# A change to a kernel

A Trainium2 kernel in Tile. Each change is traced through the code before it is run; then its result is given, and at the end why.

## The inputs

From the reference program:

~~~python
D_MODEL = 2048
BATCH = 1
SEQ = 512
DEPTH = 1
MEM_LEN = 256
DA_HEADS = 4
DA_HEAD_DIM = 128
DA_V_DIM = 2 * DA_HEAD_DIM
RET_HEADS = 4
RET_QK_DIM = 128
RET_V_DIM = 256
MIX_WIDTH = DA_HEADS * DA_V_DIM + RET_HEADS * RET_V_DIM
COL_SIZES = (
    DA_HEADS * 2 * DA_HEAD_DIM,
    DA_HEADS * 2 * DA_HEAD_DIM,
    DA_HEADS * DA_V_DIM,
    RET_HEADS * RET_QK_DIM,
    RET_HEADS * RET_QK_DIM,
    RET_HEADS * RET_V_DIM,
    RET_HEADS * RET_V_DIM,
)
IN_COLS = sum(COL_SIZES)
XATTN_HEADS = 4
XATTN_HEAD_DIM = D_MODEL // XATTN_HEADS
D_FF = ((8 * D_MODEL + 3 * 256 - 1) // (3 * 256)) * 256
BLOCK = 128
CHUNK = 128
NORM_EPS = 1e-6
NEG_INF = -1e30
kernel_name = "hybrid_diffattn_retention_block"
_drawn_inputs = setup_inputs
def setup_inputs(seed: int = 0) -> dict:
    key = jax.random.key(seed)
    ks = jax.random.split(key, 24)
    f32 = jnp.float32
    def w(k, shape, fan_in):
        return jax.random.normal(k, shape, f32) * fan_in ** -0.5
    def gain(k, shape):
        return 1.0 + 0.02 * jax.random.normal(k, shape, f32)
    return {
        "x": jax.random.normal(ks[0], (BATCH, SEQ, D_MODEL), f32),
        "mem": jax.random.normal(ks[1], (BATCH, MEM_LEN, D_MODEL), f32),
        "norm_mix_g": gain(ks[2], (DEPTH, D_MODEL)),
        "w_in": w(ks[3], (DEPTH, D_MODEL, IN_COLS), D_MODEL),
        "lambda_q1": 0.1 * jax.random.normal(ks[4], (DEPTH, DA_HEAD_DIM), f32),
        "lambda_k1": 0.1 * jax.random.normal(ks[5], (DEPTH, DA_HEAD_DIM), f32),
        "lambda_q2": 0.1 * jax.random.normal(ks[6], (DEPTH, DA_HEAD_DIM), f32),
        "lambda_k2": 0.1 * jax.random.normal(ks[7], (DEPTH, DA_HEAD_DIM), f32),
        "da_subln_g": gain(ks[8], (DEPTH, DA_V_DIM)),
        "w_o": w(ks[9], (DEPTH, MIX_WIDTH, D_MODEL), MIX_WIDTH),
        "norm_x_g": gain(ks[10], (DEPTH, D_MODEL)),
        "norm_mem_g": gain(ks[11], (DEPTH, D_MODEL)),
        "w_xq": w(ks[12], (DEPTH, D_MODEL, D_MODEL), D_MODEL),
        "w_xk": w(ks[13], (DEPTH, D_MODEL, D_MODEL), D_MODEL),
        "w_xv": w(ks[14], (DEPTH, D_MODEL, D_MODEL), D_MODEL),
        "w_xo": w(ks[15], (DEPTH, D_MODEL, D_MODEL), D_MODEL),
        "norm_ffn_g": gain(ks[16], (DEPTH, D_MODEL)),
        "w_gate": w(ks[17], (DEPTH, D_MODEL, D_FF), D_MODEL),
        "w_up": w(ks[18], (DEPTH, D_MODEL, D_FF), D_MODEL),
        "w_down": w(ks[19], (DEPTH, D_FF, D_MODEL), D_FF),
        "norm_f_g": gain(ks[20], (D_MODEL,)),
    }
def setup_inputs(seed=0):
    import zlib
    import numpy as np
    out = dict(_drawn_inputs(seed))
    spreads = {}
    factors = {'lambda_q1': 6.996,
     'da_subln_g': 5.815,
     'norm_x_g': 8.0,
     'norm_mem_g': 8.0,
     'norm_ffn_g': 4.615,
     'norm_f_g': 2.872}
    for name, (base, spread) in spreads.items():
        noise = np.random.default_rng([zlib.crc32(name.encode()), seed]).standard_normal(out[name].shape)
        drawn = base * np.exp(spread * noise) if base else spread * noise
        out[name] = __import__('jax').numpy.asarray(drawn.astype(out[name].dtype))
    for name, factor in factors.items():
        out[name] = (out[name] * factor).astype(out[name].dtype)
    return out
~~~

## The kernel

This version passes the check below.

~~~python
import math
from contextlib import ExitStack
import numpy as np
import concourse.bass as bass
import concourse.tile as tile
from concourse import mybir
from concourse.masks import make_identity
from concourse._compat import with_exitstack
F32 = mybir.dt.float32
F32R = mybir.dt.float32r
I32 = mybir.dt.int32
AF = mybir.ActivationFunctionType
ALU = mybir.AluOpType
AX = mybir.AxisListType
PSUM = bass.MemoryType.PSUM
DRAM = bass.MemoryType.DRAM
P = 128
D = 2048
KT = D // P
T = 512
NT = T // P
MEM = 256
MT = MEM // P
HEADS = 4
DFF = 5632
NB = DFF // 512
EPS = 1e-6
LAM_INIT = 0.8 - 0.6 * math.exp(-0.3 * 0)
C_DQ, C_DK, C_DV, C_RQ, C_RK, C_RV, C_RG = 0, 1024, 2048, 3072, 3584, 4096, 5120
SM = 128 ** -0.5
SX = 512 ** -0.5
LOADS_AHEAD = 5
SPLITS_AHEAD = 2
G_MIX, G_X, G_FFN, G_SUB, G_LAM = 0, 16, 32, 48, 50
NG = 54
def alibi_table():
    slopes = (2.0 ** (-8.0 * np.arange(1, HEADS + 1) / HEADS)).astype(np.float32)
    q = np.arange(P)[:, None]
    u = np.arange(T)[None, :]
    dist = q + (T - P) - u
    out = np.where(dist[None] >= 0, -slopes[:, None, None].astype(np.float64) * dist[None], -1e30)
    return (out / SM).astype(np.float32)
def decay_table():
    lg = np.log(1.0 - 2.0 ** (-5.0 - np.arange(HEADS))).astype(np.float32).astype(np.float64)
    j = np.arange(P)[:, None]
    t = np.arange(-P, T)[None, :]
    e = t - j
    out = np.where(e[None] >= 0, np.exp(lg[:, None, None] * np.maximum(e, 0)[None]), 0.0)
    return (out * SM).astype(np.float32)
@with_exitstack
def hybrid_block_kernel(ctx, tc, x, mem, norm_mix_g, w_in, lq1, lk1, lq2, lk2, subln_g, w_o, norm_x_g,
                        norm_mem_g, w_xq, w_xk, w_xv, w_xo, norm_ffn_g, w_gate, w_up, w_down, norm_f_g,
                        alibi, decay, out):
    nc = tc.nc
    x, mem, w_in, w_o = x[0], mem[0], w_in[0], w_o[0]
    w_xq, w_xk, w_xv, w_xo = w_xq[0], w_xk[0], w_xv[0], w_xo[0]
    w_gate, w_up, w_down, out = w_gate[0], w_up[0], w_down[0], out[0]
    ctx.enter_context(tc.manual_schedule())
    const = ctx.enter_context(tc.tile_pool(name="const", bufs=1))
    res = ctx.enter_context(tc.tile_pool(name="res", bufs=1))
    wp = ctx.enter_context(tc.tile_pool(name="wp", bufs=1))
    dram = ctx.enter_context(tc.tile_pool(name="dram", bufs=1, space=DRAM))
    ps_acc = ctx.enter_context(tc.tile_pool(name="ps_acc", bufs=4, space=PSUM))
    ps_aux = ctx.enter_context(tc.tile_pool(name="ps_aux", bufs=4, space=PSUM))
    def acc(name="acc"):
        return ps_acc.tile([P, 512], F32, tag="acc", name=name)
    def aux(name="aux"):
        return ps_aux.tile([P, 512], F32, tag="aux", name=name)
    phase = ExitStack()
    mp = phase.enter_context(tc.tile_pool(name="mp", bufs=1))
    ident = const.tile([P, P], F32, name="ident")
    make_identity(nc, ident)
    ones = const.tile([P, P], F32, name="ones")
    nc.vector.memset(ones, 1.0)
    gmrow = mp.tile([KT, P], F32, name="gmrow")
    nc.scalar.dma_start(out=gmrow, in_=norm_mem_g[0].rearrange("(k p) -> k p", p=P))
    grow = mp.tile([NG, P], F32, name="grow")
    for at, g in ((G_MIX, norm_mix_g), (G_X, norm_x_g), (G_FFN, norm_ffn_g)):
        nc.gpsimd.dma_start(out=grow[at:at + KT, :], in_=g[0].rearrange("(k p) -> k p", p=P))
    nc.gpsimd.dma_start(out=grow[G_SUB:G_SUB + 2, :], in_=subln_g[0].rearrange("(k p) -> k p", p=P))
    for n, v in enumerate((lq1, lk1, lq2, lk2)):
        nc.gpsimd.dma_start(out=grow[G_LAM + n:G_LAM + n + 1, :], in_=v)
    gm_ps = aux("gm_ps")
    nc.tensor.transpose(gm_ps[:, :KT], gmrow, ident[:KT, :KT])
    gm = const.tile([P, KT], F32, name="gm")
    nc.vector.tensor_copy(gm, gm_ps[:, :KT])
    gc = const.tile([P, NG], F32, name="gc")
    lam2 = const.tile([P, 2], F32, name="lam2")
    elam = const.tile([P, 2], F32, name="elam")
    lam = const.tile([P, 1], F32, name="lam")
    gsub = const.tile([P, 2], F32, name="gsub")
    def gains():
        g_ps = aux("g_ps")
        nc.tensor.transpose(g_ps[:, :NG], grow, ident[:NG, :NG])
        nc.vector.tensor_copy(gc, g_ps[:, :NG])
        for n in range(2):
            a = G_LAM + 2 * n
            nc.vector.tensor_tensor(out=lam2[:, n:n + 1], in0=gc[:, a:a + 1], in1=gc[:, a + 1:a + 2], op=ALU.mult)
        nc.vector.tensor_scalar(out=gsub, in0=gc[:, G_SUB:G_SUB + 2], scalar1=float(1.0 - LAM_INIT), scalar2=None,
                                op0=ALU.mult)
        yield
        l_ps = aux("l_ps")
        nc.tensor.matmul(l_ps[:, :2], ones, lam2, start=True, stop=True)
        nc.scalar.activation(elam, l_ps[:, :2], AF.Exp)
        nc.vector.scalar_tensor_tensor(out=lam, in0=elam[:, 0:1], scalar=float(LAM_INIT), in1=elam[:, 1:2],
                                       op0=ALU.add, op1=ALU.subtract)
    def tmp():
        return wp.tile([P, T], F32, tag="tmp", name="tmp", bufs=2)
    def split(hi, lo, src, scale=None):
        if scale is None:
            nc.scalar.copy(hi, src)
            nc.vector.tensor_tensor(out=lo, in0=src, in1=hi.bitcast(F32), op=ALU.subtract)
        else:
            nc.scalar.activation(hi, src, AF.Copy, scale=scale)
            nc.vector.scalar_tensor_tensor(out=lo, in0=src, scalar=scale, in1=hi.bitcast(F32),
                                           op0=ALU.mult, op1=ALU.subtract)
    def mm3(out_ap, lhs, rhs, first, last):
        (lh, ll), (rh, rl) = lhs, rhs
        nc.tensor.matmul(out_ap, lh, rh, start=first, stop=False)
        nc.tensor.matmul(out_ap, lh, rl, start=False, stop=False)
        nc.tensor.matmul(out_ap, ll, rh, start=False, stop=last)
    def rsqrt(dst, ss, n, pool):
        w = dst.shape[-1]
        v = pool.tile([P, w], F32, tag="rs_v", name="rs_v")
        nh = pool.tile([P, w], F32, tag="rs_h", name="rs_h")
        y = pool.tile([P, w], I32, tag="rs_y", name="rs_y")
        t = pool.tile([P, w], F32, tag="rs_t", name="rs_t")
        nc.vector.tensor_scalar(out=v, in0=ss, scalar1=1.0 / n, scalar2=EPS, op0=ALU.mult, op1=ALU.add)
        nc.vector.tensor_scalar(out=y, in0=v.bitcast(I32), scalar1=-0.5, scalar2=1597463007.0,
                                op0=ALU.mult, op1=ALU.add)
        nc.vector.tensor_scalar(out=nh, in0=v, scalar1=-0.5, scalar2=None, op0=ALU.mult)
        yf = y.bitcast(F32)
        for it in range(3):
            nc.vector.tensor_tensor(out=t, in0=yf, in1=yf, op=ALU.mult)
            nc.vector.tensor_tensor(out=t, in0=t, in1=nh, op=ALU.mult)
            nc.vector.scalar_tensor_tensor(out=dst if it == 2 else yf, in0=t, scalar=1.5, in1=yf,
                                           op0=ALU.add, op1=ALU.mult)
    def across(dst, cols, pool):
        b_ps = aux("b_ps")
        n = cols.shape[-1]
        for t in range(n):
            dg = pool.tile([P, P], F32, tag="diag", name="diag", bufs=2)
            nc.vector.tensor_scalar(out=dg, in0=ident, scalar1=cols[:, t:t + 1], scalar2=None, op0=ALU.mult)
            nc.tensor.matmul(b_ps[:, t * P:(t + 1) * P], ones, dg, start=True, stop=True)
        nc.vector.tensor_copy(dst, b_ps[:, :n * P])
    def token_sums(dst, sq):
        s_ps = aux("s_ps")
        n = dst.shape[-1]
        for t in range(n):
            nc.tensor.matmul(s_ps[:, t:t + 1], sq[:, t * P:(t + 1) * P], ones[:, 0:1], start=True, stop=True)
        nc.vector.tensor_copy(dst, s_ps[:, :n])
    plan = []
    raws, halves, side = {}, {}, []
    count = {"load": 0, "split": 0, "acc": 0}
    def load(i):
        raw = wp.tile([P, 1024], F32, tag="raw", name="raw", bufs=4)
        raws[i] = raw
        for view, src in plan[i]["src"](raw):
            nc.sync.dma_start(out=view, in_=src)
    def halve(i):
        raw = raws.pop(i)
        hi = wp.tile([P, 1024], F32R, tag="hi", name="hi", bufs=3)
        lo = wp.tile([P, 1024], F32R, tag="lo", name="lo", bufs=3)
        split(hi, lo, raw)
        halves[i] = (hi, lo)
    def step_side():
        for g in list(side):
            if next(g, "end") == "end":
                side.remove(g)
    def drain():
        while side:
            step_side()
    def load_more(upto):
        while count["load"] < min(upto, len(plan)):
            load(count["load"])
            count["load"] += 1
    def split_more(upto):
        while count["split"] < min(upto, len(plan)):
            halve(count["split"])
            count["split"] += 1
    def run_plan():
        for i, c in enumerate(plan):
            for f in c["early"]:
                f()
            load_more(i + LOADS_AHEAD)
            split_more(i + SPLITS_AHEAD)
            for f in c["before"]:
                f()
            c["use"](*halves.pop(i))
            if c["evac"] is not None:
                c["evac"]()
            step_side()
            if c["hook"] is not None:
                side.append(c["hook"]())
    def add(src, use, evac, hook):
        plan.append({"src": src, "use": use, "evac": evac, "hook": hook, "early": [], "before": []})
    def cols_chunk(w, k0, nk, *pieces):
        width = sum(n for _, n in pieces)
        def srcs(raw):
            v = raw.rearrange("p (k n) -> p k n", k=nk)
            at = 0
            for c0, n in pieces:
                yield v[:, :, at:at + n], w[k0:k0 + nk * P, c0:c0 + n].rearrange("(k p) n -> p k n", p=P)
                at += n
        assert nk * width == 1024
        return srcs
    def order(nk, nbanks, last):
        return [(a, b) for a in range(nbanks if last else nk) for b in range(nk if last else nbanks)]
    def feature_major(w, pieces, nk_total, rhs_of, n_moving, finish, hook=None, row0=0, bank=acc):
        width = sum(n for _, n in pieces)
        nk = 1024 // width
        nout = width // P
        banks = {}
        for k0 in range(0, nk_total, nk):
            last = k0 + nk >= nk_total
            def use(hi, lo, k0=k0, last=last):
                rhs = [rhs_of(k0 + kk) for kk in range(nk)]
                for a, b in order(nk, nout, last):
                    kk, o = (b, a) if last else (a, b)
                    if k0 == 0 and kk == 0:
                        banks[o] = bank(name="fm")
                    c = kk * width + o * P
                    mm3(banks[o][:, :n_moving], (hi[:, c:c + P], lo[:, c:c + P]), rhs[kk],
                        k0 + kk == 0, k0 + kk == nk_total - 1)
            add(cols_chunk(w, row0 + k0 * P, nk, *pieces), use,
                (lambda: [finish(o, banks[o]) for o in range(nout)]) if last else None, hook if last else None)
    def token_major(w, pieces, nk_total, lhs_of, ntok, finish, hook=None, row0=0):
        width = sum(n for _, n in pieces)
        nk = 1024 // width
        banks = {}
        for k0 in range(0, nk_total, nk):
            last = k0 + nk >= nk_total
            def use(hi, lo, k0=k0, last=last):
                for a, b in order(nk, ntok, last):
                    kk, t = (b, a) if last else (a, b)
                    if k0 == 0 and kk == 0:
                        banks[t] = acc(name="tm")
                    c = kk * width
                    mm3(banks[t][:, :width], lhs_of(k0 + kk, t), (hi[:, c:c + width], lo[:, c:c + width]),
                        k0 + kk == 0, k0 + kk == nk_total - 1)
            add(cols_chunk(w, row0 + k0 * P, nk, *pieces), use,
                (lambda: [finish(t, banks[t]) for t in range(ntok)]) if last else None, hook if last else None)
    xT = [res.tile([P, T], F32, name=f"xT{k}") for k in range(KT)]
    ah = [res.tile([P, T], F32R, name=f"ah{k}") for k in range(KT)]
    al = [res.tile([P, T], F32R, name=f"al{k}") for k in range(KT)]
    ssq = const.tile([P, T], F32, name="ssq")
    rx = const.tile([P, NT], F32, name="rx")
    xk_d = dram.tile([HEADS * P, 4 * MEM], F32, name="xk_d")
    h_d = dram.tile([HEADS * MEM, D], F32, name="h_d")
    def act_rhs(k):
        return ah[k], al[k]
    def act_lhs(k, t):
        return ah[k][:, t * P:(t + 1) * P], al[k][:, t * P:(t + 1) * P]
    mh = [mp.tile([P, MEM], F32R, name=f"mh{k}") for k in range(KT)]
    ml = [mp.tile([P, MEM], F32R, name=f"ml{k}") for k in range(KT)]
    ss_m = mp.tile([P, MT, 4], F32, name="ss_m")
    rm = mp.tile([P, MT], F32, name="rm")
    rm_bc = mp.tile([P, MEM], F32, name="rm_bc")
    def load_mem(g):
        for t in range(MT):
            nc.sync.dma_start(out=xT[MT * g + t], in_=mem[t * P:(t + 1) * P, g * 512:(g + 1) * 512])
    def turn_mem(k0):
        m_ps = aux("m_ps")
        for k2 in range(2):
            for t in range(MT):
                c = (k0 + k2) % 4 * P
                nc.tensor.transpose(m_ps[:, (k2 * MT + t) * P:(k2 * MT + t + 1) * P],
                                    xT[MT * (k0 // 4) + t][:, c:c + P], ident)
        for k2 in range(2):
            k = k0 + k2
            split(mh[k], ml[k], m_ps[:, k2 * MEM:(k2 + 1) * MEM], gm[:, k:k + 1])
    def start():
        load_mem(0)
        load_more(2)
        load_mem(1)
        load_more(4)
        load_mem(2)
        load_mem(3)
        turn_mem(0)
        split_more(1)
    def mem_stats():
        for g in range(4):
            for t in range(MT):
                junk = tmp()
                nc.scalar.activation(junk, xT[MT * g + t], AF.Square, accum_out=ss_m[:, t, g:g + 1])
            yield
        sm2 = mp.tile([P, MT], F32, name="sm2")
        nc.vector.tensor_reduce(out=sm2, in_=ss_m, op=ALU.add, axis=AX.X)
        rsqrt(rm, sm2, D, mp)
        yield
        across(rm_bc, rm, mp)
        yield
    def mem_rhs(k):
        return mh[k], ml[k]
    xv = {}
    def plan_memory(h):
        def fin_v(o, ps):
            if o == 0:
                xv[h] = (mp.tile([P, 4, MEM], F32R, tag="xvh", name="xvh", bufs=1),
                         mp.tile([P, 4, MEM], F32R, tag="xvl", name="xvl", bufs=1))
            split(xv[h][0][:, o, :], xv[h][1][:, o, :], ps[:, :MEM])
        def fin_k(o, ps):
            kst = mp.tile([P, MEM], F32, tag="kst", name="kst", bufs=2)
            nc.vector.tensor_tensor(out=kst, in0=ps[:, :MEM], in1=rm_bc, op=ALU.mult)
            nc.sync.dma_start(out=xk_d[h * P:(h + 1) * P, o * MEM:(o + 1) * MEM], in_=kst)
        feature_major(w_xv, [(h * 512, 512)], KT, mem_rhs, MEM, fin_v)
        feature_major(w_xk, [(h * 512, 512)], KT, mem_rhs, MEM, fin_k)
        for c0 in range(0, D, 512):
            def fin_h(t, ps, c0=c0):
                hst = mp.tile([P, 512], F32, tag="hst", name="hst", bufs=3)
                nc.scalar.activation(hst, ps, AF.Copy, scale=rm[:, t:t + 1])
                r0 = h * MEM + t * P
                nc.scalar.dma_start(out=h_d[r0:r0 + P, c0:c0 + 512], in_=hst)
            def lhs(k, t):
                return xv[h][0][:, k, t * P:(t + 1) * P], xv[h][1][:, k, t * P:(t + 1) * P]
            token_major(w_xo, [(c0, 512)], 4, lhs, MT, fin_h, row0=h * 512)
    ss_x = mp.tile([P, NT, 8], F32, name="ss_x")
    def prepare_x():
        yield from mem_stats()
        yield from gains()
        stages = {}
        def fetch(g):
            stages[g] = mp.tile([P, NT, 256], F32, tag="stage", name="x_st", bufs=2)
            nc.sync.dma_start(out=stages[g], in_=x[:, g * 256:(g + 1) * 256].rearrange("(t p) c -> p t c", p=P))
        fetch(0)
        yield
        yield
        for g in range(8):
            st = stages.pop(g)
            if g < 7:
                fetch(g + 1)
            banks = []
            for kk in range(2):
                t_ps = aux("xt_ps")
                for t in range(NT):
                    nc.tensor.transpose(t_ps[:, t * P:(t + 1) * P], st[:, t, kk * P:(kk + 1) * P], ident)
                banks.append(t_ps)
                yield
                nc.vector.tensor_copy(xT[g * 2 + kk], banks[kk])
            for t in range(NT):
                junk = tmp()
                nc.scalar.activation(junk[:, :256], st[:, t, :], AF.Square, accum_out=ss_x[:, t, g:g + 1])
                if t % 2:
                    yield
        sx4 = mp.tile([P, NT], F32, name="sx4")
        nc.vector.tensor_reduce(out=sx4, in_=ss_x, op=ALU.add, axis=AX.X)
        rsqrt(rx, sx4, D, mp)
        yield
        r_bc = mp.tile([P, T], F32, name="r_bc")
        across(r_bc, rx, mp)
        yield
        for k in range(KT):
            xn = tmp()
            nc.vector.tensor_tensor(out=xn, in0=xT[k], in1=r_bc, op=ALU.mult)
            yield
            split(ah[k], al[k], xn, gc[:, G_MIX + k:G_MIX + k + 1])
            yield
    live = {}
    pool = {}
    def half_pair(tag, shape, bufs=1):
        return (pool[0].tile(shape, F32R, tag=tag + "h", name=tag + "h", bufs=bufs),
                pool[0].tile(shape, F32R, tag=tag + "l", name=tag + "l", bufs=bufs))
    def sub(pair, *idx):
        return pair[0][idx], pair[1][idx]
    def plan_values(h):
        def fin_v(t, ps):
            if t == 0:
                live["v", h] = half_pair("v", [P, NT, 256])
            split(*sub(live["v", h], slice(None), t), ps[:, :256])
        def fin_vg(t, ps):
            fin_v(t, ps)
            if t == 0:
                live["g", h] = pool[0].tile([P, NT, 256], F32, tag="gate", name="gate", bufs=1)
            nc.scalar.activation(live["g", h][:, t, :], ps[:, 256:], AF.Silu)
        if h < 4:
            token_major(w_in, [(C_DV + h * 256, 256)], KT, act_lhs, NT, fin_v)
        else:
            r = h - 4
            token_major(w_in, [(C_RV + r * 256, 256), (C_RG + r * 256, 256)], KT, act_lhs, NT, fin_vg)
    def plan_qk(h):
        def fin_diff(o, ps):
            if o == 0:
                live["qk", h] = half_pair("qk", [P, 4, T])
            split(*sub(live["qk", h], slice(None), o), ps)
        if h < 4:
            feature_major(w_in, [(C_DQ + h * 256, 256), (C_DK + h * 256, 256)], KT, act_rhs, T, fin_diff,
                          hook=lambda: diff_head(h))
        else:
            r = h - 4
            feature_major(w_in, [(C_RQ + r * P, P), (C_RK + r * P, P)], KT, act_rhs, T, fin_diff,
                          hook=lambda: ret_head(h))
    def head_norm(om, ss):
        rs = pool[0].tile([P, NT], F32, tag="rs", name="rs", bufs=1)
        rsqrt(rs, ss, 256, pool[0])
        return rs
    def to_mixed(h, om, scale):
        mx = half_pair("mx", [P, 2, T])
        live["mx", h] = mx
        banks = []
        for e in range(2):
            t_ps = aux("mx_ps")
            for t in range(NT):
                nc.tensor.transpose(t_ps[:, t * P:(t + 1) * P], om[:, t, e * P:(e + 1) * P], ident)
            banks.append(t_ps)
        yield
        for e in range(2):
            split(mx[0][:, e, :], mx[1][:, e, :], banks[e], scale(e))
    def diff_head(h):
        qk = live["qk", h]
        tab = pool[0].tile([P, 640], F32, tag="tab", name="tab", bufs=1)
        nc.sync.dma_start(out=tab[:, :T], in_=alibi[h])
        om = pool[0].tile([P, NT, 256], F32, tag="om", name="om", bufs=1)
        ss = pool[0].tile([P, NT], F32, tag="ss", name="ss", bufs=1)
        stage = {}
        def scores(i):
            nk = max(256, (i + 1) * P)
            banks = []
            for c in range(2):
                s_ps = aux("s_ps")
                mm3(s_ps[:, :nk], sub(qk, slice(None), c, slice(i * P, (i + 1) * P)),
                    sub(qk, slice(None), 2 + c, slice(0, nk)), True, True)
                banks.append(s_ps)
            stage["s", i] = banks
        def exps(i):
            n = (i + 1) * P
            e = pool[0].tile([P, 2, (P, 2 * P, T, T)[i]], F32, tag=("e3", "e1", "gate", "e3")[i], name="e", bufs=1)
            st = pool[0].tile([P, 8], F32, tag="st", name="st", bufs=4)
            for c in range(2):
                nc.vector.tensor_tensor_reduce(out=e[:, c, :n], in0=stage["s", i][c][:, :n], in1=tab[:, T - n:T],
                                               op0=ALU.add, op1=ALU.max, scale=SM, scalar=-3e38,
                                               accum_out=st[:, c:c + 1])
            nc.vector.tensor_scalar(out=st[:, 2:4], in0=st[:, 0:2], scalar1=-1.0, scalar2=None, op0=ALU.mult)
            for c in range(2):
                nc.scalar.activation(e[:, c, :n], e[:, c, :n], AF.Exp, bias=st[:, 2 + c:3 + c],
                                     accum_out=st[:, 4 + c:5 + c])
            stage["e", i] = (e, st)
        def combine(i):
            n = (i + 1) * P
            e, st = stage["e", i]
            nc.vector.reciprocal(st[:, 6:8], st[:, 4:6])
            nc.vector.tensor_scalar(out=e[:, 1, :n], in0=e[:, 1, :n], scalar1=st[:, 7:8], scalar2=lam,
                                    op0=ALU.mult, op1=ALU.mult)
            nc.vector.scalar_tensor_tensor(out=e[:, 0, :n], in0=e[:, 0, :n], scalar=st[:, 6:7],
                                           in1=e[:, 1, :n], op0=ALU.mult, op1=ALU.subtract)
        def turn(i):
            e, _ = stage.pop(("e", i))
            t_ps = aux("at_ps")
            for j in range(i + 1):
                nc.tensor.transpose(t_ps[:, j * P:(j + 1) * P], e[:, 0, j * P:(j + 1) * P], ident)
            stage["t", i] = t_ps
        def halve_weights(i):
            n = (i + 1) * P
            stage["a", i] = half_pair("at" if i % 2 else "at0", [P, n])
            split(*stage["a", i], stage.pop(("t", i))[:, :n])
        def values(i):
            v, at = live["v", h], stage.pop(("a", i))
            o_ps = aux("o_ps")
            for j in range(i + 1):
                mm3(o_ps[:, :256], sub(at, slice(None), slice(j * P, (j + 1) * P)), sub(v, slice(None), j),
                    j == 0, j == i)
            stage["o", i] = o_ps
        def collect(i):
            o_ps = stage.pop(("o", i))
            nc.vector.tensor_copy(om[:, i, :], o_ps[:, :256])
            junk = tmp()[:, :256]
            nc.scalar.activation(junk, o_ps[:, :256], AF.Square, accum_out=ss[:, i:i + 1])
        steps = ((0, scores), (3, turn), (5, values), (1, exps), (2, combine), (4, halve_weights), (6, collect))
        for n in range(NT + 6):
            for late, f in steps:
                if 0 <= n - late < NT:
                    f(n - late)
            yield
        rs = head_norm(om, ss)
        for t in range(NT):
            nc.vector.tensor_scalar(out=om[:, t, :], in0=om[:, t, :], scalar1=rs[:, t:t + 1], scalar2=None,
                                    op0=ALU.mult)
        yield
        yield from to_mixed(h, om, lambda e: gsub[:, e:e + 1])
    def ret_head(h):
        qk = live["qk", h]
        tab = pool[0].tile([P, 640], F32, tag="tab", name="tab", bufs=1)
        nc.sync.dma_start(out=tab, in_=decay[h - 4])
        om = pool[0].tile([P, NT, 256], F32, tag="om", name="om", bufs=1)
        ss = pool[0].tile([P, NT], F32, tag="ss", name="ss", bufs=1)
        rts, all_banks, outs = [], [], []
        for p in range(2):
            nj = 2 * p + 2
            i0 = p * 256
            banks = []
            for j in range(nj):
                if j % 2 == 0:
                    banks.append(aux("rs_ps"))
                mm3(banks[-1][:, (j % 2) * 256:(j % 2 + 1) * 256], sub(qk, slice(None), 1, slice(j * P, (j + 1) * P)),
                    sub(qk, slice(None), 0, slice(i0, i0 + 256)), True, True)
            all_banks.append(banks)
        yield
        for p in range(2):
            nj = 2 * p + 2
            i0 = p * 256
            st = pool[0].tile([P, nj, 256], F32, tag=("e1", "e3")[p], name="rst", bufs=1)
            rt = half_pair("at" if p else "at0", [P, nj, 256])
            for j in range(nj):
                a = i0 - j * P + P
                nc.vector.tensor_tensor(out=st[:, j, :], in0=all_banks[p][j // 2][:, (j % 2) * 256:(j % 2 + 1) * 256],
                                        in1=tab[:, a:a + 256], op=ALU.mult)
            yield
            split(rt[0], rt[1], st)
            rts.append(rt)
            yield
        while ("g", h) not in live:
            yield
        yield
        v = live["v", h]
        for p in range(2):
            o_ps = aux("ro_ps")
            for ii in range(2):
                i = 2 * p + ii
                for j in range(i + 1):
                    mm3(o_ps[:, ii * 256:(ii + 1) * 256], sub(rts[p], slice(None), j, slice(ii * P, (ii + 1) * P)),
                        sub(v, slice(None), j), j == 0, j == i)
            outs.append(o_ps)
        yield
        for p in range(2):
            nc.vector.tensor_copy(om[:, 2 * p:2 * p + 2, :], outs[p].rearrange("p (i c) -> p i c", i=2))
            for ii in range(2):
                junk = tmp()[:, :256]
                nc.scalar.activation(junk, outs[p][:, ii * 256:(ii + 1) * 256], AF.Square,
                                     accum_out=ss[:, 2 * p + ii:2 * p + ii + 1])
        rs = head_norm(om, ss)
        gate = live["g", h]
        for t in range(NT):
            nc.vector.scalar_tensor_tensor(out=om[:, t, :], in0=om[:, t, :], scalar=rs[:, t:t + 1],
                                           in1=gate[:, t, :], op0=ALU.mult, op1=ALU.mult)
        yield
        yield from to_mixed(h, om, lambda e: None)
    def plan_wo(h, done=None):
        for c0 in range(0, D, 512):
            def fin(o, ps, c0=c0):
                k = c0 // P + o
                nc.vector.tensor_tensor(out=xT[k], in0=xT[k], in1=ps, op=ALU.add)
                if done is not None:
                    done(k)
            feature_major(w_o, [(c0, 512)], 2, lambda k: sub(live["mx", h], slice(None), k), T, fin, row0=h * 256)
    prep = {"done": KT, "ready": 0, "gen": None}
    def prepare(at):
        prep.update(done=0, ready=0)
        for k in range(KT):
            while prep["ready"] <= k:
                yield
            split(ah[k], al[k], xT[k], gc[:, at + k:at + k + 1])
            prep["done"] = k + 1
            square(k)
            if k % 2:
                yield
        yield
        st4 = wp.tile([P, NT], F32, tag="st4", name="st4", bufs=1)
        token_sums(st4, ssq)
        yield
        rsqrt(rx, st4, D, wp)
    def square(k):
        if k == 0:
            nc.scalar.activation(ssq, xT[k], AF.Square)
        else:
            sq = tmp()
            nc.scalar.activation(sq, xT[k], AF.Square)
            nc.vector.tensor_tensor(out=ssq, in0=ssq, in1=sq, op=ALU.add)
    def start_prepare(at):
        prep["gen"] = prepare(at)
        side.append(prep["gen"])
        next(prep["gen"])
    def prepared_rhs(k):
        while prep["done"] <= k:
            next(prep["gen"])
        return ah[k], al[k]
    marks = []
    def plan_xq(h):
        def fin(o, ps):
            if o == 0:
                live["xq"] = half_pair("xq", [P, 4, T])
            split(*sub(live["xq"], slice(None), o), ps)
        def fetch():
            live["raw"] = pool[0].tile([P, 4, MEM], F32, tag="xe", name="xkr", bufs=1)
            nc.sync.dma_start(out=live["raw"].rearrange("p o m -> p (o m)"), in_=xk_d[h * P:(h + 1) * P, :])
        def halve_keys():
            live["xk"] = half_pair("xk", [P, 4, MEM])
            split(*live["xk"], live["raw"])
        feature_major(w_xq, [(h * 512, 512)], KT, prepared_rhs, T, fin, hook=lambda: cross_head(h))
        marks.append((len(plan) - 3, fetch))
        marks.append((len(plan) - 1, halve_keys))
    def cross_head(h):
        xk = live["xk"]
        xq = live["xq"]
        banks = []
        for i in range(NT):
            if i % 2 == 0:
                banks.append(aux("xs_ps"))
            for d in range(4):
                mm3(banks[-1][:, (i % 2) * MEM:(i % 2 + 1) * MEM], sub(xq, slice(None), d, slice(i * P, (i + 1) * P)),
                    sub(xk, slice(None), d), d == 0, d == 3)
        yield
        sc = pool[0].tile([P, 5, NT], F32, tag="xst", name="xst", bufs=1)
        nc.vector.tensor_scalar(out=sc[:, 0, :], in0=rx, scalar1=float(SX), scalar2=None, op0=ALU.mult)
        e = pool[0].tile([P, NT, MEM], F32, tag="xe", name="xe", bufs=1)
        for b in range(2):
            nc.vector.tensor_reduce(out=sc[:, 1, 2 * b:2 * b + 2], in_=banks[b].rearrange("p (i m) -> p i m", i=2),
                                    op=ALU.max, axis=AX.X)
        nc.vector.scalar_tensor_tensor(out=sc[:, 2, :], in0=sc[:, 1, :], scalar=-1.0, in1=sc[:, 0, :],
                                       op0=ALU.mult, op1=ALU.mult)
        for i in range(NT):
            nc.scalar.activation(e[:, i, :], banks[i // 2][:, (i % 2) * MEM:(i % 2 + 1) * MEM], AF.Exp,
                                 scale=sc[:, 0, i:i + 1], bias=sc[:, 2, i:i + 1], accum_out=sc[:, 3, i:i + 1])
        yield
        nc.vector.reciprocal(sc[:, 4, :], sc[:, 3, :])
        for i in range(NT):
            nc.vector.tensor_scalar(out=e[:, i, :], in0=e[:, i, :], scalar1=sc[:, 4, i:i + 1], scalar2=None,
                                    op0=ALU.mult)
        banks = []
        for m in range(MT):
            t_ps = aux("xt_ps")
            for i in range(NT):
                nc.tensor.transpose(t_ps[:, i * P:(i + 1) * P], e[:, i, m * P:(m + 1) * P], ident)
            banks.append(t_ps)
        yield
        pt = live["pt"]
        for m in range(MT):
            split(*sub(pt, slice(None), h * MT + m), banks[m])
        live["pt_done"] = h
    def pt_rhs(k):
        while live["pt_done"] < k // MT:
            step_side()
        return sub(live["pt"], slice(None), k)
    def plan_xo():
        for c0 in range(0, D, 512):
            def fin(o, ps, c0=c0):
                k = c0 // P + o
                nc.vector.tensor_tensor(out=xT[k], in0=xT[k], in1=ps, op=ALU.add)
                prep["ready"] = k + 1
            feature_major(h_d, [(c0, 512)], HEADS * MT, pt_rhs, T, fin)
    turns = [0]
    def alternate():
        turns[0] += 1
        return (acc, aux)[turns[0] % 2 == 0]
    def plan_gate(b):
        def fin(o, ps):
            t = tmp()
            nc.vector.tensor_tensor(out=t, in0=ps, in1=live["r_bc"], op=ALU.mult)
            s = pool[0].tile([P, T], F32, tag=f"gs{o}", name="gs", bufs=1)
            nc.scalar.activation(s, t, AF.Silu)
            nc.vector.tensor_tensor(out=s, in0=s, in1=live["r_bc"], op=ALU.mult)
            live["s", o] = s
        feature_major(w_gate, [(b * 512, 512)], KT, prepared_rhs, T, fin, bank=alternate())
    def plan_up(b):
        def fin(o, ps):
            if o == 0:
                live["a"] = half_pair("a", [P, 4, T])
            s = live["s", o]
            nc.vector.tensor_tensor(out=s, in0=ps, in1=s, op=ALU.mult)
            split(*sub(live["a"], slice(None), o), s)
        feature_major(w_up, [(b * 512, 512)], KT, prepared_rhs, T, fin, bank=alternate())
    def plan_down(b):
        for c0 in range(0, D, 512):
            def fin(o, ps, c0=c0):
                k = c0 // P + o
                nc.vector.tensor_tensor(out=xT[k], in0=xT[k], in1=ps, op=ALU.add)
                prep["ready"] = k + 1
            feature_major(w_down, [(c0, 512)], 4, lambda k: sub(live["a"], slice(None), k), T, fin, row0=b * 512,
                          bank=alternate())
    def last_weights():
        raw = {}
        def fetch(j):
            raw[j] = wp.tile([P, 1024], F32, tag="raw", name="raw", bufs=4)
            r0, c0 = (NB - 1) * 512 + j % 2 * 256, j // 2 * 512
            nc.sync.dma_start(out=raw[j].rearrange("p (k n) -> p k n", k=2),
                              in_=w_down[r0:r0 + 256, c0:c0 + 512].rearrange("(k p) n -> p k n", p=P))
        fetch(0)
        fetch(1)
        yield
        for j in range(KT // 2):
            for kk in range(2):
                split(ah[2 * j + kk], al[2 * j + kk], raw[j][:, kk * 512:(kk + 1) * 512])
            if j + 2 < KT // 2:
                fetch(j + 2)
            yield
    def turn_residual():
        live["y"] = [pool[0].tile([P, D], F32, name=f"y{t}") for t in range(NT)]
        for k0 in range(0, KT, 4):
            for t in range(NT):
                t_ps = acc("y_ps")
                for k in range(4):
                    nc.tensor.transpose(t_ps[:, k * P:(k + 1) * P], xT[k0 + k][:, t * P:(t + 1) * P], ident)
                nc.vector.tensor_copy(live["y"][t][:, k0 * P:k0 * P + 512], t_ps)
                if t % 2:
                    yield
        for c in range(4):
            nc.gpsimd.dma_start(out=xT[c], in_=norm_f_g[c * 512:(c + 1) * 512].partition_broadcast(P))
    def finish():
        a = live["a"]
        for t in range(NT):
            y = live["y"][t]
            ss = wp.tile([P, 4], F32, tag="yss", name="yss", bufs=2)
            banks = [(aux if t % 2 else acc)("y") for c in range(4)]
            for u, v in order(4, 4, t > 0):
                k, c = (v, u) if t else (u, v)
                w = 4 * c + k
                mm3(banks[c], (a[0][:, k, t * P:(t + 1) * P], a[1][:, k, t * P:(t + 1) * P]), (ah[w], al[w]),
                    k == 0, k == 3)
            for c in range(4):
                yc = y[:, c * 512:(c + 1) * 512]
                nc.vector.tensor_tensor(out=yc, in0=yc, in1=banks[c], op=ALU.add)
                sq = tmp()
                nc.scalar.activation(sq, yc, AF.Square, accum_out=ss[:, c:c + 1])
                nc.vector.tensor_tensor(out=yc, in0=yc, in1=xT[c], op=ALU.mult)
            s1 = wp.tile([P, 1], F32, tag="ys1", name="ys1", bufs=2)
            nc.vector.tensor_reduce(out=s1, in_=ss, op=ALU.add, axis=AX.X)
            rsqrt(rx[:, t:t + 1], s1, D, wp)
            for c in range(4):
                yc = y[:, c * 512:(c + 1) * 512]
                if c % 2:
                    nc.scalar.activation(yc, yc, AF.Copy, scale=rx[:, t:t + 1])
                else:
                    nc.vector.tensor_scalar(out=yc, in0=yc, scalar1=rx[:, t:t + 1], scalar2=None, op0=ALU.mult)
                nc.sync.dma_start(out=out[t * P:(t + 1) * P, c * 512:(c + 1) * 512], in_=yc)
    def new_phase(name):
        def begin():
            phase.close()
            pool[0] = phase.enter_context(tc.tile_pool(name=name, bufs=1))
        return begin
    def before(f):
        marks.append((len(plan), f))
    for h in range(HEADS):
        plan_memory(h)
    before(drain)
    before(new_phase("mix"))
    for h in range(8):
        plan_qk(h)
        plan_values(h)
        if h >= 1:
            plan_wo(h - 1)
    before(drain)
    before(lambda: start_prepare(G_X))
    plan_wo(7, lambda k: prep.update(ready=k + 1))
    before(new_phase("cross"))
    def begin_cross():
        live["pt"] = half_pair("pt", [P, HEADS * MT, T])
        live["pt_done"] = -1
    before(begin_cross)
    for h in range(HEADS):
        plan_xq(h)
    before(lambda: start_prepare(G_FFN))
    plan_xo()
    def begin_ffn():
        live["r_bc"] = pool[0].tile([P, T], F32, name="r_bc")
    def spread():
        while prep["gen"] in side:
            step_side()
        across(live["r_bc"], rx, wp)
    before(new_phase("ffn"))
    before(begin_ffn)
    plan_gate(0)
    marks.append((len(plan) - 1, spread))
    plan_up(0)
    for b in range(1, NB):
        plan_gate(b)
        plan_down(b - 1)
        plan_up(b)
    marks.append((len(plan) - 9, lambda: side.append(last_weights())))
    marks.append((len(plan) - 8, lambda: side.append(turn_residual())))
    for i, f in marks:
        plan[i]["before"].append(f)
    for n in range(1, KT // 2):
        plan[n - 1]["early"].append(lambda n=n: turn_mem(2 * n))
    plan[KT // 2]["early"].append(lambda: side.append(prepare_x()))
    start()
    run_plan()
    drain()
    finish()
    phase.close()
_INS = ['x', 'mem', 'norm_mix_g', 'w_in', 'lambda_q1', 'lambda_k1', 'lambda_q2', 'lambda_k2', 'da_subln_g', 'w_o',
        'norm_x_g', 'norm_mem_g', 'w_xq', 'w_xk', 'w_xv', 'w_xo', 'norm_ffn_g', 'w_gate', 'w_up', 'w_down',
        'norm_f_g']
_OUTS = [((1, T, D), 'float32')]
def kernel(**inputs):
    import concourse.bacc as _bacc
    from concourse.bass_utils import run_bass_kernel_spmd as _run
    nc = _bacc.Bacc("TRN2", target_bir_lowering=False, num_devices=1)
    arrays, args = {}, []
    given = {name: np.ascontiguousarray(inputs[name]) for name in _INS}
    given["alibi"] = alibi_table()
    given["decay"] = decay_table()
    for name, a in given.items():
        arrays[f"in_{name}_dram"] = a
        args.append(nc.dram_tensor(f"in_{name}_dram", a.shape, mybir.dt.from_np(a.dtype), kind="ExternalInput").ap())
    for i, (shape, dtype) in enumerate(_OUTS):
        dt = mybir.dt.from_np(np.dtype(dtype))
        args.append(nc.dram_tensor(f"out_{i}_dram", shape, dt, kind="ExternalOutput").ap())
    with tile.TileContext(nc) as tc:
        hybrid_block_kernel(tc, *args)
    r = _run(nc, [arrays], core_ids=[0])
    got = tuple(r.results[0][f"out_{i}_dram"] for i in range(len(_OUTS)))
    return got[0]
~~~

## The check

Each version is built for the chip and then run in the instruction-level simulator with its race detector on. The run must end, and the outputs must be finite and agree with the reference within bounds. A version can fail by a data race, a semaphore race, a deadlock, NaN or inf, wrong values, a read of memory that it has not written, or a refusal by the build. The simulator fills memory that was never written with NaN and refuses most reads of bytes that still belong to an earlier tile. Tile gives a tile its slot at its first write; tiles of one tag take their slots in the order in which the code first writes them, while other ready work may be reordered; a deadlock over slots is found when the kernel is built. The race detector takes semaphore waits and drains, with what follows from them, as order. Queue order serves between TensorE's matmuls and transposes, except in the row-tile case below; on another engine it does not order a compute instruction's write after an earlier compute instruction's read, whatever the distance. It also counts as data races, when nothing orders them, two engines on one PSUM bank and 32-partition quadrant, reads included; two matmuls from different row tiles of one tiling mode into one bank and quadrant; and two Pool instructions in which different Q7 cores both read or both write the same 16 partitions, the cores being counted from each operand's start partition. A wait on an engine's compute instruction covers its earlier compute instructions. Most reads of SBUF or PSUM bytes last written under another tensor's name are refused, padding included.

## Change 1, to the kernel above

~~~diff
--- before.py
+++ after.py
@@ -29,8 +29,8 @@
 C_DQ, C_DK, C_DV, C_RQ, C_RK, C_RV, C_RG = 0, 1024, 2048, 3072, 3584, 4096, 5120
 SM = 128 ** -0.5
 SX = 512 ** -0.5
-LOADS_AHEAD = 5
-SPLITS_AHEAD = 2
+LOADS_AHEAD = 6
+SPLITS_AHEAD = 3
 G_MIX, G_X, G_FFN, G_SUB, G_LAM = 0, 16, 32, 48, 50
 NG = 54
 def alibi_table():
@@ -135,13 +135,17 @@
             nc.vector.tensor_tensor(out=t, in0=t, in1=nh, op=ALU.mult)
             nc.vector.scalar_tensor_tensor(out=dst if it == 2 else yf, in0=t, scalar=1.5, in1=yf,
                                            op0=ALU.add, op1=ALU.mult)
-    def across(dst, cols, pool):
+    def across(dst, cols):
+        n = cols.shape[-1]
+        dg = tmp()
+        for t in range(n):
+            nc.vector.tensor_scalar(out=dg[:, t * P:(t + 1) * P], in0=ident, scalar1=cols[:, t:t + 1], scalar2=None,
+                                    op0=ALU.mult)
+        yield
         b_ps = aux("b_ps")
-        n = cols.shape[-1]
         for t in range(n):
-            dg = pool.tile([P, P], F32, tag="diag", name="diag", bufs=2)
-            nc.vector.tensor_scalar(out=dg, in0=ident, scalar1=cols[:, t:t + 1], scalar2=None, op0=ALU.mult)
-            nc.tensor.matmul(b_ps[:, t * P:(t + 1) * P], ones, dg, start=True, stop=True)
+            nc.tensor.matmul(b_ps[:, t * P:(t + 1) * P], ones, dg[:, t * P:(t + 1) * P], start=True, stop=True)
+        yield
         nc.vector.tensor_copy(dst, b_ps[:, :n * P])
     def token_sums(dst, sq):
         s_ps = aux("s_ps")
@@ -189,11 +193,12 @@
             c["use"](*halves.pop(i))
             if c["evac"] is not None:
                 c["evac"]()
-            step_side()
+            if c["side"]:
+                step_side()
             if c["hook"] is not None:
                 side.append(c["hook"]())
     def add(src, use, evac, hook):
-        plan.append({"src": src, "use": use, "evac": evac, "hook": hook, "early": [], "before": []})
+        plan.append({"src": src, "use": use, "evac": evac, "hook": hook, "early": [], "before": [], "side": True})
     def cols_chunk(w, k0, nk, *pieces):
         width = sum(n for _, n in pieces)
         def srcs(raw):
@@ -288,7 +293,7 @@
         nc.vector.tensor_reduce(out=sm2, in_=ss_m, op=ALU.add, axis=AX.X)
         rsqrt(rm, sm2, D, mp)
         yield
-        across(rm_bc, rm, mp)
+        yield from across(rm_bc, rm)
         yield
     def mem_rhs(k):
         return mh[k], ml[k]
@@ -300,7 +305,7 @@
                          mp.tile([P, 4, MEM], F32R, tag="xvl", name="xvl", bufs=1))
             split(xv[h][0][:, o, :], xv[h][1][:, o, :], ps[:, :MEM])
         def fin_k(o, ps):
-            kst = mp.tile([P, MEM], F32, tag="kst", name="kst", bufs=2)
+            kst = mp.tile([P, MEM], F32, tag="kst", name="kst", bufs=4)
             nc.vector.tensor_tensor(out=kst, in0=ps[:, :MEM], in1=rm_bc, op=ALU.mult)
             nc.sync.dma_start(out=xk_d[h * P:(h + 1) * P, o * MEM:(o + 1) * MEM], in_=kst)
         feature_major(w_xv, [(h * 512, 512)], KT, mem_rhs, MEM, fin_v)
@@ -347,7 +352,7 @@
         rsqrt(rx, sx4, D, mp)
         yield
         r_bc = mp.tile([P, T], F32, name="r_bc")
-        across(r_bc, rx, mp)
+        yield from across(r_bc, rx)
         yield
         for k in range(KT):
             xn = tmp()
@@ -461,7 +466,7 @@
             stage["o", i] = o_ps
         def collect(i):
             o_ps = stage.pop(("o", i))
-            nc.vector.tensor_copy(om[:, i, :], o_ps[:, :256])
+            nc.scalar.copy(om[:, i, :], o_ps[:, :256])
             junk = tmp()[:, :256]
             nc.scalar.activation(junk, o_ps[:, :256], AF.Square, accum_out=ss[:, i:i + 1])
         steps = ((0, scores), (3, turn), (5, values), (1, exps), (2, combine), (4, halve_weights), (6, collect))
@@ -521,7 +526,7 @@
             outs.append(o_ps)
         yield
         for p in range(2):
-            nc.vector.tensor_copy(om[:, 2 * p:2 * p + 2, :], outs[p].rearrange("p (i c) -> p i c", i=2))
+            nc.scalar.copy(om[:, 2 * p:2 * p + 2, :], outs[p].rearrange("p (i c) -> p i c", i=2))
             for ii in range(2):
                 junk = tmp()[:, :256]
                 nc.scalar.activation(junk, outs[p][:, ii * 256:(ii + 1) * 256], AF.Square,
@@ -684,13 +689,15 @@
     def turn_residual():
         live["y"] = [pool[0].tile([P, D], F32, name=f"y{t}") for t in range(NT)]
         for k0 in range(0, KT, 4):
+            banks = []
             for t in range(NT):
                 t_ps = acc("y_ps")
                 for k in range(4):
                     nc.tensor.transpose(t_ps[:, k * P:(k + 1) * P], xT[k0 + k][:, t * P:(t + 1) * P], ident)
-                nc.vector.tensor_copy(live["y"][t][:, k0 * P:k0 * P + 512], t_ps)
-                if t % 2:
-                    yield
+                banks.append(t_ps)
+            yield
+            for t in range(NT):
+                nc.vector.tensor_copy(live["y"][t][:, k0 * P:k0 * P + 512], banks[t])
         for c in range(4):
             nc.gpsimd.dma_start(out=xT[c], in_=norm_f_g[c * 512:(c + 1) * 512].partition_broadcast(P))
     def finish():
@@ -704,22 +711,23 @@
                 w = 4 * c + k
                 mm3(banks[c], (a[0][:, k, t * P:(t + 1) * P], a[1][:, k, t * P:(t + 1) * P]), (ah[w], al[w]),
                     k == 0, k == 3)
+            gained = [xT[4 + (4 * t + c) % 12] for c in range(4)]
             for c in range(4):
                 yc = y[:, c * 512:(c + 1) * 512]
                 nc.vector.tensor_tensor(out=yc, in0=yc, in1=banks[c], op=ALU.add)
                 sq = tmp()
                 nc.scalar.activation(sq, yc, AF.Square, accum_out=ss[:, c:c + 1])
-                nc.vector.tensor_tensor(out=yc, in0=yc, in1=xT[c], op=ALU.mult)
+                nc.vector.tensor_tensor(out=gained[c], in0=yc, in1=xT[c], op=ALU.mult)
             s1 = wp.tile([P, 1], F32, tag="ys1", name="ys1", bufs=2)
             nc.vector.tensor_reduce(out=s1, in_=ss, op=ALU.add, axis=AX.X)
             rsqrt(rx[:, t:t + 1], s1, D, wp)
             for c in range(4):
-                yc = y[:, c * 512:(c + 1) * 512]
                 if c % 2:
-                    nc.scalar.activation(yc, yc, AF.Copy, scale=rx[:, t:t + 1])
+                    nc.scalar.activation(gained[c], gained[c], AF.Copy, scale=rx[:, t:t + 1])
                 else:
-                    nc.vector.tensor_scalar(out=yc, in0=yc, scalar1=rx[:, t:t + 1], scalar2=None, op0=ALU.mult)
-                nc.sync.dma_start(out=out[t * P:(t + 1) * P, c * 512:(c + 1) * 512], in_=yc)
+                    nc.vector.tensor_scalar(out=gained[c], in0=gained[c], scalar1=rx[:, t:t + 1], scalar2=None,
+                                            op0=ALU.mult)
+                nc.sync.dma_start(out=out[t * P:(t + 1) * P, c * 512:(c + 1) * 512], in_=gained[c])
     def new_phase(name):
         def begin():
             phase.close()
@@ -736,6 +744,9 @@
         plan_values(h)
         if h >= 1:
             plan_wo(h - 1)
+            if h < 7:
+                for c in plan[-4:]:
+                    c["side"] = False
     before(drain)
     before(lambda: start_prepare(G_X))
     plan_wo(7, lambda k: prep.update(ready=k + 1))
@@ -753,23 +764,23 @@
     def spread():
         while prep["gen"] in side:
             step_side()
-        across(live["r_bc"], rx, wp)
+        side.append(across(live["r_bc"], rx))
     before(new_phase("ffn"))
     before(begin_ffn)
     plan_gate(0)
-    marks.append((len(plan) - 1, spread))
+    marks.append((len(plan) - 5, spread))
     plan_up(0)
     for b in range(1, NB):
         plan_gate(b)
         plan_down(b - 1)
         plan_up(b)
     marks.append((len(plan) - 9, lambda: side.append(last_weights())))
-    marks.append((len(plan) - 8, lambda: side.append(turn_residual())))
+    marks.append((len(plan) - 8, lambda: side.insert(0, turn_residual())))
     for i, f in marks:
         plan[i]["before"].append(f)
     for n in range(1, KT // 2):
         plan[n - 1]["early"].append(lambda n=n: turn_mem(2 * n))
-    plan[KT // 2]["early"].append(lambda: side.append(prepare_x()))
+    plan[5]["early"].append(lambda: side.append(prepare_x()))
     start()
     run_plan()
     drain()
~~~

### Trace

1. Hunks in order:
 - `LOADS_AHEAD` 5→6 and `SPLITS_AHEAD` 2→3: tags `raw` (4 slots), `hi`/`lo` (3).
 - `across`: now a generator; diagonals go into one `tmp` tile (2 slots) instead of `diag`; one `aux` bank is held over a yield.
 - `run_plan`/`add`: a `side` flag.
 - `mem_stats`, `prepare_x`: `yield from across`.
 - `kst` bufs 2→4.
 - `collect` and `ret_head`: PSUM to `om` copied on ScalarE instead of VectorE.
 - `turn_residual`: four `acc` banks held over a yield, copied in the next step.
 - `finish`: the product goes to `gained`, tiles `xT[4..15]`, and out from there.
 - `plan_wo(0..5)` chunks do not step `side`.
 - `spread` at gate(0) chunk 3 instead of 7; `turn_residual` inserted at the front; `prepare_x` begins at chunk 5 instead of 8.

2. Prefetch, first trip. `start()` loads raws 0-3 and halves 0. Trip 0 runs `load_more(6)`: load 4 takes raw 0's slot; load 5 needs raw 1, whose `halve(1)` comes later, in `split_more(3)`. Is this a slot deadlock? `halve(1)` needs raw 1 (loaded earlier on the sync queue), `hi`/`lo` slot 1 (free), and ScalarE and VectorE, whose earlier work in the code depends on nothing behind load 5. So load 5 merely waits. Trip 1: load 6 needs raw 2, halved in trip 0. Middle trip i: load i+5 needs raw i+1, halved in trip i-1; `halve(i+2)` needs the `hi` slot of i-1, read by `use(i-1)`. Both precede in the code.

3. Prefetch at the end, N = len(plan). In trip N-9 the loads reach N-4 and the splits N-7. Then `last_weights` fetches f0 and f1 under `raw`. The order of first writes is N-6, N-5, N-4, f0, f1, N-3, f2, N-2, f3, N-1, f4, f5, f6, f7. f1 needs `halve(N-6)` in trip N-8. N-3 needs the f0 split, made after `use(N-8)`, whose halves were made in trip N-10. f2 needs `halve(N-5)` in trip N-7, behind `use(N-8)`. N-2 needs the f1 split of trip N-7; f3 needs `halve(N-4)`; N-1 needs the f2 split of trip N-6; f4 needs `halve(N-3)`. No release depends on the load that waits for it, nor on a later one. Each `split(ah[2j]...)` still follows the up(10) chunk that reads that pair: j=0 after N-8, j=7 after N-1. No cycle.

4. `across` for the memory. Does `rm_bc` exist before `fin_k`? `prepare_x` steps: trips 5-8 the four squares, 9 `rsqrt`, 10 diagonals, 11 matmuls, 12 the copy to `rm_bc`. `fin_k` of head 0 first runs in the evac of chunk 15, so the write comes first. `rm` is first used by `fin_h` after that. The squares of trips 5 and 6 overlap `turn_mem` (last in trip 6), but both only read `xT`; the first write of `xT` by x comes after trip 12. The diagonals fill 256 columns of `dg` and only those are read. No other `tmp` user runs between the write and the matmuls.

5. `across` in FFN. `spread` runs before the use of chunk 3 and steps `prepare(G_FFN)` to its end; `prep["ready"]` has reached 16 with the last `plan_xo` chunk, so the loop ends. `rx` is thus written first. Diagonals are made after chunk 3, matmuls after 4, `r_bc` copied after 5; `fin` reads it after chunk 7. `b_ps` is an `aux` bank: gate(0) draws call 1 of `alternate()`, which is `acc`; up(0) draws `aux` only at chunk 8. Closed.

6. Skipped steps. A `diff_head` needs 13 steps (10 loop yields, norm, transposes, splits). For heads 0-2, from its hook to the next: values 4, wo now 0, qk 8, giving 12; step 13 falls in the first chunk of values(h+1), before `plan_wo(h)`. For heads 0-2 the next head's first step is in the same `step_side`, but later in the list, and its `tab`, `om` and `ss` have had their last readers by then. `values(0)` at step 6 finds `live["v", h]`, set by the fourth chunk; `values(3)` at step 9 precedes the next `v`. `qk` is read in steps 1-4, before the next qk evac. `mx` of head h is written after wo(h-1).

7. Retention heads. `values` has 8 chunks; `("g", h)` is set at the eighth, before step 8. Steps 9-12 fall in qk(h+1) chunks 1-4, before wo(h). wo(6) keeps stepping, and a drain precedes wo(7). The shared tag `gate`: the i=2 weights of head 3 are last read by its transposes at step 6, long before head 4's gate evac.

8. ScalarE copies: PSUM read and fp32 SBUF write are legal for ScalarE by the Trainium skill's PSUM page. Both readers of the bank are now on one engine. The later VectorE scaling of `om` is a tracked dependency. The rearranged view `p i c` has the same shape as `om[:, 2p:2p+2, :]`.

9. `turn_residual`. down(9)'s last group takes an odd call, `acc`, evacuated in trip N-9; up(10) takes an even call, `aux`. The four `acc` banks are therefore free at N-8, and each next four follow the copies in the same step. Five steps finish by trip N-4; the `norm_f_g` DMAs into `xT[0..3]` follow all transposes.

10. `finish`. `gained` for t=0,1,2 is xT[4..7], [8..11], [12..15]; for t=3 it is [4..7] again. Does t=3 overwrite bytes the output DMA of t=0 still reads? That is a write after read on one tile, which Tile tracks and waits on. The gains in xT[0..3] are never targets. The old residual values in xT[4..15] were already copied into `y` and are dead. The DMA reads `gained` after its scaling, so values agree with the former in-place product.

11. Space: `kst` gains 2 KiB, while `diag` leaves 1 KiB each in `mp` and `wp`; the memory phase is even, the others fall.

12. Weighing. The riskiest new access is load 5 of trip 0, claiming raw 1's slot before its halving is written; `split_more`'s independent `halve(1)` closes it. Nearest after that is `r_bc`, closed by the copy two chunks before its reader. No fault stands; the forecast is a pass.

Verdict before the run: it passes the check (chance of passing: 88 in 100).

### Result

The version passed the check.

## Why change 1 passed

A near version read memory that it had not written, or went out of bounds:

~~~text
RuntimeError: Attempt to read data for sbuf tensor rm_bc_190 (id: 100) accessed memory that's uninitialized
~~~

From that version to this one:

~~~diff
--- before.py
+++ after.py
@@ -781,5 +781,5 @@
     for n in range(1, KT // 2):
         plan[n - 1]["early"].append(lambda n=n: turn_mem(2 * n))
-    plan[KT // 2]["early"].append(lambda: side.append(prepare_x()))
+    plan[5]["early"].append(lambda: side.append(prepare_x()))
     start()
     run_plan()
~~~

The riskiest place is `rm_bc`. The code makes `across` a generator with two yields, so `yield from across(rm_bc, rm)` spreads one side step over three. From the start of `prepare_x` to the copy into `rm_bc` there are now eight `step_side` calls: four of squares, one with `rsqrt`, then diagonals, matmuls and copy.

`feature_major(w_xv, ...)` makes chunks 0-7 and `feature_major(w_xk, ...)` chunks 8-15, so head 0's `fin_k` reads `rm_bc` in the evac of chunk 15. In `run_plan`, `c["evac"]()` stands before `step_side()`.

The near version appends `prepare_x()` at `plan[KT // 2]`, chunk 8. Its steps fall in trips 8 to 15, and the copy comes in trip 15 just after the evac that reads it. The message names exactly that tensor: `rm_bc_190`, uninitialized. With `plan[5]` the copy comes in trip 12, three chunks before the reader. Before the change, chunk 8 sufficed, because the undivided `across` ran in trip 13.

The deciding rule comes from the code and the message: the write must precede the read in the code's order, since the simulator refuses most reads of bytes never written, this one of `rm_bc` included. The early start is harmless to `xT`: squares in trips 5 and 6 share it with `turn_mem` only as readers.

On a chip. No chip run of this version is shown, and a pass in the simulator leaves that open.

The trace in hindsight. The forecast was right. Step 4 decided it: its count (squares in trips 5-8, `rsqrt` 9, diagonals 10, matmuls 11, copy 12, reader in the evac of 15) recounts exactly, and moving the start to 8 puts the copy in trip 15, after that evac, as the near version's message shows. One remark in step 4 is loose: `rm` is first read by the diagonals of `across` in trip 10, not by `fin_h`; this is still after its write in trip 9, so nothing changes. Step 12 names load 5 of trip 0 and then the FFN `r_bc` as riskiest and leaves out `rm_bc`, the one the near run shows to break. The pass settles the doubts over raw slots in steps 2 and 3 and over skipped side steps in steps 6 and 7, for the simulator.

To carry over. When a helper run from a step-by-step side list gains yields, recount the steps from its start to its write against the chunk whose evac reads the result, noting whether the evac or the side step comes first in a trip.
